# A change to a kernel

A Trainium2 kernel in raw Bass. Each change is traced through the code before it is run; then its result is given, and at the end why.

## The inputs

From the reference program:

~~~python
D_MODEL = 1024
BATCH = 1
SEQ = 256
DEPTH = 2
HEAD_DIM = 64
SWA_HEADS = 6
SWA_KV_HEADS = 2
SWA_WINDOW = 128
SWA_BLOCK = 128
SSD_HEADS = 6
SSD_HEAD_DIM = 64
SSD_D_INNER = SSD_HEADS * SSD_HEAD_DIM
SSD_GROUPS = 2
SSD_STATE = 64
SSD_CONV = 5
SSD_CHUNK = 128
DIFF_HEADS = 4
DIFF_QK_DIM = 32
DIFF_V_DIM = 2 * DIFF_QK_DIM
DIFF_Q_BLOCK = 128
N_ALIBI_HEADS = SWA_HEADS + DIFF_HEADS
A_Q_DIM = SWA_HEADS * HEAD_DIM
A_KV_DIM = SWA_KV_HEADS * HEAD_DIM
SSD_BC_DIM = SSD_GROUPS * SSD_STATE
SSD_CONV_DIM = SSD_D_INNER + 2 * SSD_BC_DIM
SSD_DT_DIM = 2 * SSD_HEADS
DIFF_QK_WIDTH = DIFF_HEADS * 2 * DIFF_QK_DIM
DIFF_V_WIDTH = DIFF_HEADS * DIFF_V_DIM
D_IN = A_Q_DIM + 2 * A_KV_DIM + SSD_D_INNER + SSD_CONV_DIM + SSD_DT_DIM + 2 * DIFF_QK_WIDTH + DIFF_V_WIDTH
D_MIX = A_Q_DIM + SSD_D_INNER + DIFF_V_WIDTH
N_EXPERT_GROUPS = 4
EXPERTS_PER_GROUP = 8
N_EXPERTS = N_EXPERT_GROUPS * EXPERTS_PER_GROUP
EXPERT_TOP_K = 2
D_FF_EXPERT = 512
NORM_EPS = 1e-6
~~~

The reference program's inputs, by name, type and shape:

~~~text
x: float32 [1, 256, 1024]
attn_norm_w: float32 [2, 1024]
w_in: float32 [2, 1024, 2444]
swa_sink: float32 [2, 6]
ssd_conv_w: float32 [2, 5, 640]
ssd_conv_b: float32 [2, 640]
ssd_dt_bias: float32 [2, 2, 6]
ssd_a_log: float32 [2, 2, 6]
ssd_d: float32 [2, 6]
ssd_norm_w: float32 [2, 384]
diff_lambda: float32 [2, 4, 32]
diff_subln_w: float32 [2, 64]
w_out: float32 [2, 1024, 1024]
ffn_norm_w: float32 [2, 1024]
w_router_group: float32 [2, 1024, 4]
b_router_group: float32 [2, 4]
w_router_expert: float32 [2, 1024, 32]
b_router_expert: float32 [2, 32]
w_gate: float32 [2, 32, 1024, 512]
w_up: float32 [2, 32, 1024, 512]
w_down: float32 [2, 32, 512, 1024]
final_norm_w: float32 [1024]
~~~

## The kernel

This version passes the check below. Parts that the changes do not touch are left out, as marked.

~~~python
import math
from contextlib import ExitStack
import concourse.bass as bass
from concourse import mybir
ALU = mybir.AluOpType
ACT = mybir.ActivationFunctionType
AX_X = mybir.AxisListType.X
F32 = mybir.dt.float32
BF16 = mybir.dt.bfloat16
I32 = mybir.dt.int32
P = 128
DEPTH, SEQ, D = 2, 256, 1024
TT = SEQ // P
KC = D // P
EPS = 1e-6
NEG = -1e30
A_H, A_KV, A_D = 6, 2, 64
REP = A_H // A_KV
WINDOW = 128
S_H, S_P, S_N, S_G, TAPS = 6, 64, 64, 2, 5
S_IN = S_H * S_P
S_REP = S_H // S_G
C_H, C_QK, C_V = 4, 32, 64
A_Q, A_K = A_H * A_D, A_KV * A_D
S_CONV = S_IN + 2 * S_G * S_N
CC = S_CONV // P
O_AQ = 0
O_AK = O_AQ + A_Q
O_AV = O_AK + A_K
O_Z = O_AV + A_K
O_XBC = O_Z + S_IN
O_DT = O_XBC + S_CONV
O_CQ = O_DT + 2 * S_H
O_CK = O_CQ + 2 * C_H * C_QK
O_CV = O_CK + 2 * C_H * C_QK
D_IN = O_CV + C_H * C_V
D_MIX = A_Q + S_IN + C_H * C_V
MC = D_MIX // P
SLOPE = [2.0 ** (-8.0 * (i + 1) / (A_H + C_H)) for i in range(A_H + C_H)]
A_SCALE, C_SCALE = A_D ** -0.5, C_QK ** -0.5
W_IN_PIECES = [(O_XBC, 512), (O_XBC + 512, O_CK - O_XBC - 512), (O_AQ, O_AV), (O_AV, O_XBC - O_AV), (O_CK, D_IN - O_CK)]
W_OUT_PIECES = [(0, 512), (512, 512)]
OUT_ROWS = MC // 2
PIECES = len(W_IN_PIECES) + len(W_OUT_PIECES)
PW = 512
NG, EPG = 4, 8
NE = NG * EPG
FF = 512
FC = FF // P
SLOTS = 32
NQ = P // SLOTS
GQ, DQ = FF // NQ, D // NQ
MORE = SEQ // SLOTS - 1
HALF = KC // 2
SUM_ORDER = (0, 2, 3, 1)
CHUNK = KC * PW
RING, LATE, REACH = 8, 3, 7
EDGES = (0, NE - 1)
WEIGHTS = ([("in", n) for n in range(len(W_IN_PIECES))] + [("out", n) for n in range(len(W_OUT_PIECES))]
           + [(part, e) for e in range(NE) for part in (("front", "back", "down") if e in EDGES else ("gate", "up", "down"))])
PLACE = {c: n for n, c in enumerate(WEIGHTS)}
ALL = [(li, part, n) for li in range(DEPTH) for part, n in WEIGHTS]
K_AN, K_FN, K_CW, K_CB = 0, KC, 2 * KC, 2 * KC + CC * TAPS
NCOL = K_CB + CC
ROWS = 32 + 2 * S_H
R_SN = 0
R_SL = R_SN + S_IN
R_D = R_SL + C_V
R_DTB = R_D + S_H
R_AL = R_DTB + 2 * S_H
R_SK = R_AL + 2 * S_H
R_LP = R_SK + A_H
R_LI = R_LP + 4 * C_QK
R_RB = R_LI + 2
NROW = R_RB + NG + NE
ORDER = """
# ... lines 77 to 86 left out
STEPS = [(name, *map(int, index)) for name, *index in (step.split(".") for step in ORDER.split())]
ON_PE = {"xT", "rs", "xbc", "dt", "cq", "aq", "ak", "cum", "xs", "cb", "cumT", "rows", "aS", "cS", "y", "vz", "pT", "ck", "cv", "oa", "od",
         "yT", "cT", "outA", "outB", "fT", "lg", "seed", "cnt", "rank", "ov"}
ON_DVE = {"xc2", "wt", "cnt", "sq", "xbc", "cq", "aq", "ak", "ck", "par", "lam", "dt", "dta", "conv", "silu", "cum", "xdt", "seg", "row", "sc", "nm", "y", "zs", "ybn", "ycn", "sd", "rs2",
          "lg", "route", "rank", "ov"}
ON_ACT = {"sq", "rs", "par", "lam", "dta", "cumT", "silu", "row", "sc", "vz", "zs", "pT", "cv", "oa", "od", "yT", "cT",
          "xT", "xs", "cb", "sa", "xn2", "route"}
def shared(step):
    return step[0] == "fT"
def on(engine, step):
    if engine == "pe":
        return step[0] in ON_PE
    if shared(step):
        return (step[1] % 2 == 0) == (engine == "act")
    return step[0] in (ON_DVE if engine == "dve" else ON_ACT)
COUNT = {e: {} for e in ("pe", "act", "dve")}
# ... lines 103 to 106 left out
def piece_of(step):
    kind = step[0]
    if kind in ("outA", "outB"):
        return len(W_IN_PIECES) + (kind == "outB")
    return {"xbc": int(step[-1] == 4), "dt": 1, "cq": 1, "aq": 2, "ak": 2, "vz": 3, "ck": 4, "cv": 4}.get(kind)
USERS = [[step for step in COUNT["pe"] if piece_of(step) == n] for n in range(PIECES)]
FREED_BY = [steps[-1] for steps in USERS]
HT_USERS = [step for step in COUNT["pe"] if piece_of(step) in range(len(W_IN_PIECES))]
LATE_FREED_BY = [("y", S_H - 1), ("outB", NQ - 1), ("lg",)]
def freed_when(li, part, n):
    if part in ("in", "out"):
        return (li, 0, PE_PLACE[FREED_BY[n if part == "in" else len(W_IN_PIECES) + n]])
    return (li, 1 + n, {"front": 0, "down": 2}.get(part, 1))
# ... lines 120 to 133 left out
        when = freed_when(li, part, n)
        free.append((when, pick[1], (li, part, n)))
    return slot_of, held_by
PE_PLACE = {step: i for i, step in enumerate(COUNT["pe"])}
SLOT_OF, HELD_BY = place_chunks()
TRANSFERS = {c: 2 if c[1] in ("front", "back") else 1 for c in ALL}
USES = {c: TRANSFERS[c] + sum(TRANSFERS[b] for b in ALL[:i] if SLOT_OF[b] == SLOT_OF[c]) for i, c in enumerate(ALL)}
def reader(step):
    if shared(step):
        return "act" if step[1] % 2 == 0 else "dve"
    return "dve" if step[0] in ("xbc", "cq", "aq", "ak", "ck", "dt", "cum", "sc", "y", "lg", "cnt", "rank", "ov") else "act"
PE_STEPS = list(COUNT["pe"])
FIRST_OUT = PE_STEPS.index(("outA", 0))
AT = {step: i for i, step in enumerate(STEPS)}
HEAD = [i % A_KV * REP + i // A_KV for i in range(A_H)]
def tenants(step):
    if step[0] == "aS":
        return [("sc", A_KV * step[1] + i) for i in range(A_KV)]
    if step[0] == "cS":
        return [("sc", A_H + 4 * step[1] + i) for i in range(4)]
    if step[0] == "rows":
        return [("row", 2 * step[1] + 1, d) for d in range(2)]
    return [step]
def read_at(tenant):
    at = AT[tenant]
    if tenant[0] == "pT" and tenant[1] >= 2:
        h = tenant[1]
        at = max(at, AT["oa", min(h // 2 - 1, 2)] if h < A_H + 2 else AT["od", h - A_H - 2])
    return at
BANK, HELD = {}, {}
_held_by = {}
for _i, _s in enumerate(PE_STEPS):
    if _s[0] == "seed":
        continue
    for _t in tenants(_s):
# ... lines 169 to 172 left out
        else:
            _b = min(range(0 if _i < FIRST_OUT else 4, 8), key=lambda k: (read_at(_held_by[k]) if k in _held_by else -1, k))
        BANK[_t] = _b
        if _b in _held_by and _s[0] != "outB":
            HELD.setdefault(_s, []).append(_held_by[_b])
        _held_by[_b] = _t
def build_encoder(nc, x_in, cols, rows, w_in, w_out, w_router, w_gate, w_up, w_down, final_w, out):
    with ExitStack() as ctx:
        def sem(name):
            return ctx.enter_context(nc.semaphore(name))
        base = [-(-nc.sbuf_base // 64) * 64]
        def sb(name, shape, dt=F32, at=None):
            size = math.prod(shape[1:]) * (2 if dt == BF16 else 4)
            here = at[0] if at is not None else base[0]
            t = nc.alloc_sbuf_tensor_at(name, shape, dt, offset=here)
            (at if at is not None else base)[0] = here + -(-size // 64) * 64
            return t
        scratch = [base[0]]
# ... lines 191 to 194 left out
        fnk = sb("fnk", [P, KC])
        rowp = sb("rowp", [P, NROW])
        ident = sb("ident", [P, P])
        upto = sb("upto", [P, P])
        since = sb("since", [P, P])
        before = sb("before", [P, P])
        ones = sb("ones", [P, P])
        smask = sb("smask", [P, 2, P])
        dist = sb("dist", [P, TT * P + P])
        distw = sb("distw", [P, TT * P + P])
        iota = sb("iota", [P, SEQ + SLOTS])
        tie = sb("tie", [P, NE])
        prior = sb("prior", [1, 2])
        more = sb("more", [1, 2 * NE + 1], I32)
        ring = sb("ring", [P, RING + LATE, CHUNK])
        late = [base[0] - (LATE - i) * CHUNK * 4 for i in range(LATE)]
        arena = late[2]
        q = [late[0]]
        xn = sb("xn", [P, TT, D], at=q)
        xtok = sb("xtok", [P, TT, S_IN], at=q)
        xc = sb("xc", [P, CC, SEQ], at=q)
        assert q[0] <= late[1]
        q = [late[0]]
        xdt = sb("xdt", [P, 2, TT, S_IN], at=q)
        CBs = [sb("CBs0", [P, TT, SEQ], at=q)]
        q = [late[0] + 4 * (TT * D + TT * S_IN)]
        E = [sb(f"E{i}", [P, 3, P], at=q) for i in range(2)]
# ... lines 222 to 225 left out
        mixT = hT
        aqT = sb("aqT", [P, REP, SEQ], at=q)
        akT = sb("akT", [P, SEQ], at=q)
        cqT = sb("cqT", [P, 2, SEQ], at=q)
# ... lines 230 to 232 left out
        PAD = SEQ + TAPS - 1
# ... lines 234 to 239 left out
        cv = sb("cv", [P, TT, C_H * C_V], at=m)
        pbuf = [sb(f"pbuf{i}", [P, TT, SEQ], at=m) for i in range(3)]
        ptb = [sb(f"ptb{i}", [P, TT, SEQ], at=m) for i in range(2)]
        tmp = sb("tmp", [P, S_IN], at=m)
        st = sb("st", [P, 32], at=m)
        root = sb("root", [P, 4 * TT], at=m)
        root_row = sb("root_row", [P, SEQ], at=m)
        dts = sb("dts", [P, TT, 2 * S_H], at=m)
        dta = sb("dta", [P, TT, ROWS], at=m)
        sp = sb("sp", [P, 4, TT * 2 * S_H], at=m)
        cum = sb("cum", [P, TT, 3, 2 * S_H], at=m)
        den = sb("den", [P, 14, TT], at=m)
        nmx = sb("nmx", [P, 3, 14, TT], at=m)
        aneg = sb("aneg", [P, 2 * S_H], at=m)
        taps = sb("taps", [P, CC * (TAPS + 1)], at=m)
        nsink = sb("nsink", [P, A_H], at=m)
        lam = sb("lam", [P, 4], at=m)
        lpt = sb("lpt", [P, 2, C_QK], at=m)
        slw = sb("slw", [P, C_V], at=m)
        q = [arena]
        squares = sb("squares", [P, TT, D], at=q)
        hT2 = sb("hT2", [P, KC, SEQ], at=q)
        assert q[0] <= base[0]
        m2 = [base[0]]
        xh = sb("xh", [P, TT, D], at=m2)
# ... lines 265 to 278 left out
        R = sb("R", [P, TT, NE], at=m2)
        W = sb("W", [P, TT, NE], at=m2)
# ... lines 281 to 294 left out
        ps = [ctx.enter_context(nc.psum_tensor(f"ps{i}", [P, 512], F32)) for i in range(8)]
        b_prep, b_gate, b_places, b_y = ps[4], ps[5], ps[6], ps[7]
        done = {e: sem(f"{e}_step_done") for e in ("pe", "act", "dve")}
        consts_ready, x_loaded, params_ready, router_ready = sem("consts_ready"), sem("x_loaded"), sem("params_ready"), sem("router_ready")
        more_cleared, ident_ready = sem("more_cleared"), sem("ident_ready")
        head_landed = sem("head_landed")
        landed = [sem(f"landed{i}") for i in range(RING + LATE)]
        names = ("prep_ready", "gather_mm", "xg_ready", "places_mm", "places_copied", "front_mm", "hidden_mm", "tanh_ready", "actT_ready",
                 "down_mm", "y_copied", "combined")
        M = {n: sem(n) for n in names}
        V = {n: sem("extra_" + n) for n in names}
        bank_summed, last_down_half = sem("bank_summed"), sem("last_down_half")
        sums_read_dve, sums_read_act = sem("sums_read_dve"), sem("sums_read_act")
        final_act, final_dve, fw_loaded, stored = sem("final_act"), sem("final_dve"), sem("fw_loaded"), sem("stored")
        NCONST = 20
        def nth(li, who, *steps):
            return li * len(COUNT[who]) + max(COUNT[who][step] for step in steps)
        def chunk(li, part, n):
            slot = SLOT_OF[li, part, n]
            return slot, landed[slot], 16 * USES[li, part, n]
        def gate_half(li, e):
            return 0 if e in EDGES else int(chunk(li, "gate", e)[0] > chunk(li, "up", e)[0]) * GQ
        def passes_before(eng, e):
            return eng.value_load(more[0:1, NE + e:NE + e + 1], min_val=0, max_val=DEPTH * 2 * SEQ // SLOTS)
        def extra_passes(eng, e):
            return eng.value_load(more[0:1, e:e + 1], min_val=0, max_val=MORE)
        left_at = {}
        block = ctx.enter_context(nc.Block())
        @block.sync
        def _(sp_):
            x_v = x_in.rearrange("o (t p) d -> p (o t) d", p=P)
            sp_.dma_start(x[:, :, :], x_v).then_inc(x_loaded, 16)
            def load(li, part, n):
                slot, signal, _ = chunk(li, part, n)
                to = ring[:, slot, :]
                if part == "in":
                    c0, w = W_IN_PIECES[n]
                    to = to[:, 0:KC * w].rearrange("p (k n) -> p k n", k=KC)
                    src = w_in[li, :, c0:c0 + w].rearrange("(k p) n -> p k n", p=P)
                    if n == 0:
                        sp_.dma_start(to[:, 0:HALF, :], src[:, 0:HALF, :]).then_inc(head_landed, 16)
                        to, src = to[:, HALF:, :], src[:, HALF:, :]
                elif part == "out":
                    to = to.rearrange("p (c n) -> p c n", c=OUT_ROWS)
                    src = w_out[li, n * OUT_ROWS * P:(n + 1) * OUT_ROWS * P, :].rearrange("(c p) n -> p c n", p=P)
                elif part == "down":
                    src = w_down[li, n, :, :].rearrange("(p c) d -> p (c d)", c=FC)
                    if n == NE - 1:
                        half = FC // 2 * D
                        sp_.dma_start(to[:, 0:half], src[:, 0:half]).then_inc(last_down_half, 16)
                        to, src = to[:, half:], src[:, half:]
                elif part in ("gate", "up"):
                    src = (w_gate if part == "gate" else w_up)[li, n, :, :].rearrange("(p k) f -> p (k f)", k=KC)
                else:
                    k0 = HALF * FF * (part == "back")
                    for h, w in enumerate((w_gate, w_up)):
                        src = w[li, n, :, :].rearrange("(p k) f -> p (k f)", k=KC)[:, k0:k0 + HALF * FF]
                        sp_.dma_start(to[:, h * HALF * FF:(h + 1) * HALF * FF], src).then_inc(signal, 16)
                    return
                sp_.dma_start(to, src).then_inc(signal, 16)
            def wait_freed(li, holder):
                if holder[0] == "late":
# ... lines 357 to 371 left out
            def load_params(li):
                sp_.dma_start(colp[:, :], cols[li, :, :]).then_inc(params_ready, 16)
                sp_.dma_start(rowp[:, :], rows[li, :].partition_broadcast(P)).then_inc(params_ready, 16)
            def load_router(li):
                sp_.dma_start(wr[:, :, :], w_router[li, :, :].rearrange("(k p) n -> p k n", p=P)).then_inc(router_ready, 16)
                for b in range(KC):
                    sp_.dma_start(fnk[b::KC, :], cols[li, :, K_FN + b:K_FN + b + 1].rearrange("(k a) o -> a (k o)", k=KC),
                                  allow_slow_non_contiguous=True
                                  ).then_inc(router_ready, 16)
# ... lines 381 to 402 left out
        def _(pool):
            g = nc.gpsimd
            n = [0]
            def put(ins):
                n[0] += 1
                ins.then_inc(consts_ready, 1)
            def sync():
                pool.wait_ge(consts_ready, n[0])
            g.memset(more[:, :], 0).then_inc(more_cleared, 1)
            g.memset(ident[:, :], 0.0).then_inc(ident_ready, 1)
            pool.wait_ge(ident_ready, 1)
            g.affine_select(out=ident[:, :], in_=ident[:, :], compare_op=ALU.not_equal, fill=1.0, base=0,
                            pattern=[[-1, P]], channel_multiplier=1).then_inc(ident_ready, 1)
            for t in (upto, since, before, ones):
                put(g.memset(t[:, :], 1.0))
            put(g.memset(smask[:, :, :], -NEG))
            put(g.memset(prior[:, :], 0.0))
            put(g.iota(dist[:, :], pattern=[[-1, TT * P + P]], base=P, channel_multiplier=1,
                       allow_small_or_imprecise_dtypes=True))
            put(g.iota(iota[:, :], pattern=[[1, SEQ + SLOTS]], base=0, channel_multiplier=0,
                       allow_small_or_imprecise_dtypes=True))
            put(g.iota(tie[:, :], pattern=[[-1, NE]], base=64, channel_multiplier=0,
                       allow_small_or_imprecise_dtypes=True))
            sync()
            row = [[1, P]]
            back = [[-1, P]]
            put(g.affine_select(out=upto[:, :], in_=upto[:, :], compare_op=ALU.is_ge, fill=0.0, base=0,
                                pattern=row, channel_multiplier=-1))
            put(g.affine_select(out=since[:, :], in_=since[:, :], compare_op=ALU.is_ge, fill=0.0, base=0,
                                pattern=back, channel_multiplier=1))
            put(g.affine_select(out=before[:, :], in_=before[:, :], compare_op=ALU.is_ge, fill=0.0, base=-1,
                                pattern=row, channel_multiplier=-1))
            put(g.affine_select(out=smask[:, 0, :], in_=smask[:, 0, :], compare_op=ALU.is_ge, fill=NEG, base=0,
                                pattern=row, channel_multiplier=-1))
            put(g.affine_select(out=smask[:, 1, :], in_=smask[:, 1, :], compare_op=ALU.is_ge, fill=NEG, base=0,
                                pattern=back, channel_multiplier=1))
            put(g.tensor_scalar(distw[:, :], dist[:, :], -1.0, None, ALU.mult))
            sync()
            wide, ediw = [[-1, TT * P + P]], [[1, TT * P + P]]
            put(g.affine_select(out=distw[:, :], in_=distw[:, :], compare_op=ALU.is_ge, fill=0.0, base=P,
                                pattern=wide, channel_multiplier=1))
            put(g.affine_select(out=dist[:, :], in_=dist[:, :], compare_op=ALU.is_ge, fill=0.0, base=-P,
                                pattern=ediw, channel_multiplier=-1))
            sync()
            put(g.tensor_tensor(dist[:, :], dist[:, :], distw[:, :], ALU.add))
            sync()
            put(g.affine_select(out=distw[:, :], in_=dist[:, :], compare_op=ALU.is_ge, fill=NEG, base=P + WINDOW,
                                pattern=wide, channel_multiplier=1))
            sync()
            put(g.affine_select(out=distw[:, :], in_=distw[:, :], compare_op=ALU.is_ge, fill=NEG, base=WINDOW - P,
                                pattern=ediw, channel_multiplier=-1))
            assert n[0] == NCONST
        @block.tensor
        def _(pe):
            mm, tr = nc.tensor.matmul, nc.tensor.transpose
            pe.wait_ge(ident_ready, 2)
            def gather(S, picks):
                for t in range(TT):
                    for j in range(NQ):
                        last = mm(b_prep[j * SLOTS:(j + 1) * SLOTS, 0:DQ], picks[:, t, :], xh[:, t, j * DQ:(j + 1) * DQ],
                                  start=(t == 0), stop=(t == TT - 1))
                last.then_inc(S["gather_mm"], 1)
            def places(S, weighted):
                for t in range(TT):
                    last = tr(b_places[:, t * P:(t + 1) * P], weighted[:, t, :], ident[:, :])
                last.then_inc(S["places_mm"], 1)
            def hidden(S, tokens, li, e):
                if e in EDGES:
                    for half, part in enumerate(("front", "back")):
# ... lines 472 to 474 left out
                        for k in range(HALF):
                            for j in range(NQ):
                                o = k * FF + j * GQ
                                last = mm(b_gate[j * SLOTS:(j + 1) * SLOTS, 0:2 * GQ], tokens[:, half * HALF + k, :],
                                          both[:, :, o:o + GQ], start=(half + k == 0), stop=(half == 1 and k == HALF - 1))
                        last.then_inc(S["hidden_mm" if half else "front_mm"], 1)
                    return
                (a, a_signal, a_count), (b, b_signal, b_count) = chunk(li, "gate", e), chunk(li, "up", e)
# ... lines 483 to 505 left out
            def combine(S, places_, y):
                for t in range(TT):
                    for j in range(NQ):
                        r = slice(j * SLOTS, (j + 1) * SLOTS)
                        last = mm(ps[j][:, t * DQ:(t + 1) * DQ], places_[r, t, :], y[r, :],
                                  start=False, stop=False, skip_group_check=True)
                last.then_inc(S["combined"], 1)
            for li in range(DEPTH):
                def piece(n, step=None):
                    part = ("in", n) if n < len(W_IN_PIECES) else ("out", n - len(W_IN_PIECES))
                    slot, signal, count = chunk(li, *part)
                    if n == 0 and step == HT_USERS[0]:
                        pe.wait_ge(head_landed, 16 * (li + 1))
                    elif step is None or step == USERS[n][0]:
                        pe.wait_ge(signal, count)
                    if part[0] == "out":
                        return ring[:, slot, :].rearrange("p (c n) -> p c n", c=OUT_ROWS)
                    return ring[:, slot, 0:KC * W_IN_PIECES[n][1]].rearrange("p (k n) -> p k n", k=KC)
# ... lines 524 to 527 left out
                for s in steps:
# ... lines 529 to 587 left out
                    elif kind == "cum":
                        pe.wait_ge(consts_ready, NCONST)
                        pe.wait_ge(done["dve"], nth(li, "dve", ("dta",)))
                        for t in range(TT):
# ... lines 592 to 629 left out
                    elif kind == "aS":
                        pe.wait_ge(done["dve"], nth(li, "dve", ("aq", s[1]), ("ak",)))
                        for t in range(TT):
                            for g in range(A_KV):
# ... lines 634 to 636 left out
                    elif kind == "cS":
                        pe.wait_ge(done["dve"], nth(li, "dve", ("cq", s[1]), ("ck", s[1])))
                        for t in range(TT):
                            for i in range(4):
# ... lines 641 to 660 left out
                    elif kind == "od":
                        h = s[1]
                        pe.wait_ge(done["act"], nth(li, "act", ("pT", A_H + h), ("cv",)))
                        for t in range(TT):
                            for kc in range(TT):
# ... lines 666 to 788 left out
        def _(act):
            A = nc.scalar.activation
# ... lines 791 to 793 left out
            def act_tanh(S, li, e, n):
                act.wait_ge(S["hidden_mm"], n)
                o = gate_half(li, e)
                A(th[:, :], b_gate[:, o:o + GQ], ACT.Tanh, scale=0.5).then_inc(S["tanh_ready"], 1)
            def y_copy(S, y, n):
                act.wait_ge(S["down_mm"], n)
                A(y[:, :], b_y[:, 0:DQ], ACT.Copy).then_inc(S["y_copied"], 1)
            def places_copy(S, to, n):
                act.wait_ge(S["places_mm"], n)
                A(to[:, :, :].rearrange("p t c -> p (t c)"), b_places[:, 0:SEQ], ACT.Copy).then_inc(S["places_copied"], 1)
            for li in range(DEPTH):
                if li > 0:
                    act.wait_ge(sums_read_dve, 2 * li)
                for s in STEPS:
# ... lines 808 to 836 left out
                    elif kind == "par":
                        act.wait_ge(params_ready, (li + 1) * 16 * 2)
                        last = A(aneg[:, :], rowp[:, R_AL:R_AL + 2 * S_H], ACT.Exp)
                    elif kind == "lam":
                        act.wait_ge(done["dve"], nth(li, "dve", ("par",)))
                        last = A(lam[:, 2:4], lam[:, 0:2], ACT.Exp)
                    elif kind == "dta":
                        act.wait_ge(done["dve"], nth(li, "dve", ("dt",)))
                        last = A(sp[:, 2, :], sp[:, 1, :], ACT.Exp)
                    elif kind == "silu":
                        act.wait_ge(done["dve"], nth(li, "dve", ("conv", s[1]), *([("silu", s[1] - 1)] if s[1] else [])))
# ... lines 848 to 852 left out
                    elif kind == "vz":
                        act.wait_ge(done["dve"], nth(li, "dve", ("sq",)))
                        last = A(vz[:, s[1], :], bank[:, :], ACT.Copy, scale=root[:, TT + s[1]:TT + s[1] + 1])
                    elif kind == "cv":
                        act.wait_ge(done["dve"], nth(li, "dve", ("sq",)))
                        for t in range(TT):
                            last = A(cv[:, t, :], bank[:, t * C_H * C_V:(t + 1) * C_H * C_V], ACT.Copy, scale=root[:, TT + t:TT + t + 1])
                    elif kind == "zs":
                        act.wait_ge(done["dve"], nth(li, "dve", *(("silu", c) for c in range(CC)), *([("zs", 0)] if s[1] else [])))
                        last = A(tmp[:, :], vz[:, s[1], A_K:], ACT.Tanh, scale=0.5)
                    elif kind == "cumT":
                        last = A(cumT[0:ROWS, :, :].rearrange("p d t -> p (d t)"), bank[0:ROWS, :], ACT.Copy)
                    elif kind == "row":
                        _, h, d = s
                        act.wait_ge(done["dve"], nth(li, "dve", ("seg", h, d)))
                        seg_rows, off = ps[BANK["row", h | 1, d]], h % 2 * SEQ + (1 - d) * P
                        A(E[d][:, 1, :], seg_rows[:, off:off + P], ACT.Exp, bias=cum[:, d, 2, d * S_H + h:d * S_H + h + 1])
                        last = A(E[d][:, 0:3:2, :], E[d][:, 0:3:2, :], ACT.Exp)
                    elif kind == "sc":
                        u = s[1]
                        act.wait_ge(done["dve"], nth(li, "dve", ("sc", u)))
                        pb = pbuf[u % 3]
                        for t in range(TT):
                            last = A(pb[:, t, :], pb[:, t, :], ACT.Exp, bias=nmx[:, 1, u, t:t + 1],
                                     scale=A_SCALE if u < A_H else C_SCALE, accum_out=den[:, u, t:t + 1])
                        if u < A_H:
                            last = A(nmx[:, 2, u, :], nmx[:, 1, u, :], ACT.Exp, bias=rowp[:, R_SK + HEAD[u]:R_SK + HEAD[u] + 1])
                    elif kind == "pT":
                        h = s[1]
                        if h >= 2:
                            if h < A_H:
                                act.wait_ge(done["pe"], nth(li, "pe", ("oa", h // 2 - 1)))
                            elif h < A_H + 2:
                                act.wait_ge(done["pe"], nth(li, "pe", ("oa", 2)))
                            else:
                                act.wait_ge(done["pe"], nth(li, "pe", ("od", h - A_H - 2)))
                        last = A(ptb[h % 2][:, :, :].rearrange("p a b -> p (a b)"), bank[:, :], ACT.Copy)
                    elif kind == "oa":
                        act.wait_ge(done["pe"], nth(li, "pe", *HT_USERS))
                        for h in HEAD[A_KV * s[1]:A_KV * s[1] + A_KV]:
                            half = slice(h % 2 * A_D, (h % 2 + 1) * A_D)
                            last = A(mixT[half, h // 2, :], bank[half, 0:SEQ], ACT.Copy)
                    elif kind == "od":
                        last = A(yc[:, :, s[1] * C_V:(s[1] + 1) * C_V],
                                 bank[:, 0:TT * C_V].rearrange("p (t v) -> p t v", t=TT), ACT.Copy)
                    elif kind == "yT":
                        act.wait_ge(done["pe"], nth(li, "pe", *HT_USERS))
                        last = A(mixT[:, REP:2 * REP, s[1] * P:(s[1] + 1) * P],
                                 bank[:, 0:S_IN].rearrange("p (c t) -> p c t", c=S_IN // P), ACT.Copy)
                    elif kind == "cT":
                        act.wait_ge(done["pe"], nth(li, "pe", *HT_USERS))
                        last = A(mixT[:, 2 * REP:MC, :].rearrange("p c t -> p (c t)"), bank[:, :], ACT.Copy)
                    elif kind == "fT":
                        if s[1] == 0:
                            act.wait_ge(router_ready, (li + 1) * 16 * (1 + KC))
                        for a in range(2):
                            k = 2 * s[1] + a
                            last = A(hT2[:, k, :], bank[:, a * SEQ:(a + 1) * SEQ], ACT.Copy, scale=fnk[:, k:k + 1])
                    elif kind == "route":
                        act.wait_ge(done["dve"], nth(li, "dve", ("wt",)))
                        A(ga[:, 3, :, :], ga[:, 0, :, :], ACT.Exp)
                        last = A(gs[:, 5, :], gs[:, 4, :], ACT.Exp)
                    last.then_inc(done["act"], 1)
                first = li * NE
# ... lines 917 to 930 left out
                    y_copy(M, ysb, n)
                    if e + 1 < NE:
                        places_copy(M, PwT[(e + 1) % 2], n + 1)
                for j in (2, 3):
                    act.wait_ge(bank_summed, NQ * li + SUM_ORDER.index(j) + 1)
                    A(x[:, :, j * DQ:(j + 1) * DQ], ps[j][:, :].rearrange("p (t c) -> p t c", t=TT), ACT.Copy).then_inc(sums_read_act, 1)
            act.drain()
            A(xh[:, 0, D // 2:], x[:, 0, D // 2:], ACT.Square, accum_out=part[:, 0, 1:2])
            A(xh[:, 1, D // 2:], x[:, 1, D // 2:], ACT.Square, accum_out=part[:, 1, 1:2]).then_inc(final_act, 1)
        @block.vector
        def _(dve):
            v = nc.vector
            dve.wait_ge(x_loaded, 16)
            def rsqrt(s, n, scale):
                val, y, a, b = (s[:, i * n:(i + 1) * n] for i in range(4))
                dve.drain()
                v.tensor_scalar(val, val, scale, EPS, ALU.mult, ALU.add)
                dve.drain()
                v.tensor_scalar(a.bitcast(I32), val.bitcast(I32), 1, None, ALU.logical_shift_right)
                dve.drain()
                v.tensor_scalar(y.bitcast(I32), a.bitcast(I32), -1.0, 1597463007.0, ALU.mult, ALU.add)
                for _ in range(3):
                    dve.drain()
                    v.tensor_tensor(a, y, y, ALU.mult)
                    dve.drain()
                    v.scalar_tensor_tensor(b, a, -0.5, val, ALU.mult, ALU.mult)
                    dve.drain()
                    last = v.scalar_tensor_tensor(y, b, 1.5, y, ALU.add, ALU.mult)
                return last
            RANK0 = iota[:, 1:1 + SLOTS]
            def pick(picks, rank, e, S):
                both = [P, TT, SLOTS]
                return v.tensor_tensor(picks[:, :, :], rank.unsqueeze(1).broadcast_to(both),
                                       R[:, :, e:e + 1].broadcast_to(both), ALU.is_equal).then_inc(S["prep_ready"], 1)
            def weigh(weighted, picks, e, S):
                four = [P, TT, NQ, SLOTS]
                return v.tensor_tensor(weighted[:, :, :].rearrange("p t (j s) -> p t j s", j=NQ),
                                       picks[:, :, :].unsqueeze(2).broadcast_to(four),
                                       W[:, :, e:e + 1].unsqueeze(3).broadcast_to(four), ALU.mult).then_inc(S["prep_ready"], 1)
            def prep(picks, weighted, rank, e, S):
                pick(picks, rank, e, S)
                dve.drain()
                weigh(weighted, picks, e, S)
            def activate(S, li, e, n):
                dve.wait_ge(S["tanh_ready"], n)
                o = gate_half(li, e)
                v.scalar_tensor_tensor(th[:, :], th[:, :], 1.0, b_gate[:, o:o + GQ], ALU.add, ALU.mult)
                dve.drain()
                v.scalar_tensor_tensor(th[:, :], th[:, :], 0.5, b_gate[:, GQ - o:2 * GQ - o], ALU.mult, ALU.mult)
                dve.drain()
                v.transpose(actT[:, :].rearrange("p (c s) -> p c s", c=FC), th[:, :].rearrange("p (q c) -> p c q", c=FC)
                            ).then_inc(S["actT_ready"], 1)
            def tokens_ready(S, to, n):
                dve.wait_ge(S["gather_mm"], n)
                v.transpose(to[:, :, :], b_prep[:, 0:DQ].rearrange("p (q k) -> p k q", k=KC))
                dve.drain()
                v.tensor_tensor(to[:, :, :], to[:, :, :], fnw[:, :].unsqueeze(2).broadcast_to([P, KC, SLOTS]), ALU.mult
                                ).then_inc(S["xg_ready"], 1)
            for li in range(DEPTH):
                if li > 0:
                    dve.wait_ge(sums_read_act, 2 * li)
                for s in STEPS:
# ... lines 993 to 999 left out
                    if kind == "sq":
                        v.scalar_tensor_tensor(xn[:, 0, :], x[:, 0, :], 1.0, x[:, 0, :], ALU.mult, ALU.mult,
                                               accum_out=root[:, 0:1])
                        dve.wait_ge(done["act"], nth(li, "act", ("sq",)))
                        last = rsqrt(root, TT, 1.0 / D)
                    elif kind == "sd":
                        cs = slice((NQ - 1) * DQ, D)
                        for t in range(TT):
                            last = v.scalar_tensor_tensor(squares[:, t, cs], xh[:, t, cs], 1.0, xh[:, t, cs], ALU.mult, ALU.mult,
                                                          accum_out=part[:, t, NQ - 1:NQ])
                    elif kind == "rs2":
                        dve.wait_ge(done["act"], nth(li, "act", ("sa", NQ - 2)))
                        v.tensor_reduce(st2[:, 0:TT], part[:, :, :], AX_X, ALU.add)
                        last = rsqrt(st2, TT, 1.0 / D)
                    elif kind == "xc2":
                        j = s[1]
                        cs = slice(j * DQ, (j + 1) * DQ)
                        dve.wait_ge(done["pe"], nth(li, "pe", ("outB", j)))
                        last = v.tensor_tensor(xh[:, :, cs], ps[j][:, :].rearrange("p (t c) -> p t c", t=TT), x[:, :, cs], ALU.add)
                    elif kind == "par":
                        dve.wait_ge(consts_ready, NCONST)
                        dve.wait_ge(done["act"], nth(li, "act", ("par",)))
                        v.tensor_scalar(taps[:, :], colp[:, K_CW:NCOL], 0.5, None, ALU.mult)
                        v.tensor_scalar(nsink[:, :], rowp[:, R_SK:R_SK + A_H], -1.0, None, ALU.mult)
                        v.memset(dta[:, :, :], 0.0)
                        v.memset(xpad[:, :, 0:TAPS // 2], 0.0)
                        v.memset(xpad[:, :, TAPS // 2 + SEQ:], 0.0)
                        v.tensor_scalar(slw[:, :], rowp[:, R_SL:R_SL + C_V], rowp[:, R_LI + 1:R_LI + 2], None, ALU.mult)
                        lp = rowp[:, R_LP:R_LP + 4 * C_QK].rearrange("p (a b d) -> p a b d", a=2, b=2)
                        v.tensor_tensor(lpt[:, :, :], lp[:, :, 0, :], lp[:, :, 1, :], ALU.mult)
                        dve.drain()
                        v.tensor_scalar(aneg[:, :], aneg[:, :], -1.0, None, ALU.mult)
                        dve.drain()
                        last = v.tensor_reduce(lam[:, 0:2], lpt[:, :, :], AX_X, ALU.add)
                    elif kind in ("xbc", "cq", "aq", "ak", "ck"):
                        dve.wait_ge(done["act"], nth(li, "act", ("rs",)))
                        to = {"xbc": lambda c: xpad[:, c, TAPS // 2:TAPS // 2 + SEQ], "cq": lambda c: cqT[:, c, :],
                              "aq": lambda c: aqT[:, c, :], "ak": lambda: akT[:, :], "ck": lambda c: ckT[:, c, :]}[kind](*s[1:])
                        last = v.tensor_tensor(to, bank[:, 0:SEQ], root_row[:, :], ALU.mult)
                    elif kind == "dt":
                        n = 2 * S_H
                        z, a, b, c = (sp[:, i, :] for i in range(4))
                        for t in range(TT):
                            v.scalar_tensor_tensor(sp[:, 0, t * n:(t + 1) * n], bank[:, t * n:(t + 1) * n], root[:, TT + t:TT + t + 1],
                                                   rowp[:, R_DTB:R_DTB + n], ALU.mult, ALU.add)
                        dve.drain()
                        last = v.scalar_tensor_tensor(a, z, -1.0, z, ALU.mult, ALU.min)
                    elif kind == "conv":
                        c = s[1]
                        k, kb = c * TAPS, CC * TAPS + c
                        v.tensor_scalar(xc[:, c, :], xpad[:, c, 0:SEQ], taps[:, k:k + 1], taps[:, kb:kb + 1], ALU.mult, ALU.add)
# ... lines 1051 to 1062 left out
                    elif kind == "lam":
                        dve.wait_ge(done["act"], nth(li, "act", ("lam",)))
                        last = v.tensor_scalar(lam[:, 0:1], lam[:, 3:4], lam[:, 2:3], rowp[:, R_LI:R_LI + 1],
                                    ALU.subtract, ALU.subtract)
                    elif kind == "dta":
                        dve.wait_ge(done["act"], nth(li, "act", ("dta",)))
                        n = 2 * S_H
                        z, a, u, c = (sp[:, i, :] for i in range(4))
                        v.tensor_scalar(a, u, 2.0, None, ALU.add)
                        dve.drain()
                        v.reciprocal(a, a)
# ... lines 1074 to 1107 left out
                    elif kind == "seg":
# ... lines 1109 to 1115 left out
                        for t in range(TT):
                            o = h % 2 * SEQ + t * P
                            last = v.scalar_tensor_tensor(E[d][:, 2 * t, :], seg_rows[:, o:o + P], cum[:, t, 0, c:c + 1],
                                                          smask[:, d, :], ALU.add, ALU.min)
                    elif kind == "row":
                        dve.wait_ge(done["act"], nth(li, "act", s))
# ... lines 1122 to 1133 left out
                    elif kind == "y":
                        h = s[1]
                        hs = slice(h * S_P, (h + 1) * S_P)
                        last = v.scalar_tensor_tensor(yb[:, :, hs], xtok[:, :, hs], rowp[:, R_D + h:R_D + h + 1],
                                                      bank[:, 0:TT * S_P].rearrange("p (t i) -> p t i", t=TT), ALU.mult, ALU.add)
                    elif kind == "sc":
                        u = s[1]
                        dve.wait_ge(done["pe"], nth(li, "pe", ("aS", u // A_KV) if u < A_H else ("cS", (u - A_H) // 4)))
                        if u >= 3:
                            w = u - 3
                            if w < A_H:
                                dve.wait_ge(done["pe"], nth(li, "pe", ("pT", w)))
                            elif (w - A_H) % 2 == 0:
                                dve.wait_ge(done["pe"], nth(li, "pe", ("pT", A_H + (w - A_H) // 2)))
                        pb = pbuf[u % 3]
                        table, slope = ((distw, SLOPE[HEAD[u]] / A_SCALE) if u < A_H
                                        else (dist, SLOPE[A_H + (u - A_H) // 2] / C_SCALE))
                        for t in range(TT):
                            o = P * (1 - t)
                            v.scalar_tensor_tensor(pb[:, t, :], table[:, o:o + SEQ], slope, bank[:, t * SEQ:(t + 1) * SEQ],
                                                   ALU.mult, ALU.add)
                        dve.drain()
                        v.reduce_max(nmx[:, 0, u, :], pb[:, :, :], AX_X)
                        if u < A_H:
                            dve.drain()
                            last = v.tensor_scalar(nmx[:, 1, u, :], nmx[:, 0, u, :], -A_SCALE, nsink[:, HEAD[u]:HEAD[u] + 1],
                                                   ALU.mult, ALU.min)
                        else:
                            dve.drain()
                            last = v.tensor_scalar(nmx[:, 1, u, :], nmx[:, 0, u, :], -C_SCALE, None, ALU.mult)
                    elif kind == "nm":
                        h = s[1]
                        if h < A_H:
                            u = h
                            dve.wait_ge(done["act"], nth(li, "act", ("sc", u)))
                            v.tensor_tensor(den[:, u, :], den[:, u, :], nmx[:, 2, u, :], ALU.add)
                            dve.drain()
                            v.reciprocal(den[:, u, :], den[:, u, :])
                            dve.drain()
                            for t in range(TT):
                                last = v.tensor_scalar(pbuf[u % 3][:, t, :], pbuf[u % 3][:, t, :], den[:, u, t:t + 1], None, ALU.mult)
                        else:
                            u = A_H + 2 * (h - A_H)
                            dve.wait_ge(done["act"], nth(li, "act", ("sc", u + 1)))
                            p0, p1 = pbuf[u % 3], pbuf[(u + 1) % 3]
                            v.reciprocal(den[:, u:u + 2, :], den[:, u:u + 2, :])
                            dve.drain()
                            v.tensor_scalar(den[:, u + 1, :], den[:, u + 1, :], lam[:, 0:1], None, ALU.mult)
                            for t in range(TT):
                                v.tensor_scalar(p0[:, t, :], p0[:, t, :], den[:, u, t:t + 1], None, ALU.mult)
                            dve.drain()
                            for t in range(TT):
                                last = v.scalar_tensor_tensor(p0[:, t, :], p1[:, t, :], den[:, u + 1, t:t + 1], p0[:, t, :],
                                                              ALU.mult, ALU.add)
                    elif kind == "ybn":
                        v.scalar_tensor_tensor(yb[:, :, :], yb[:, :, :], 0.5, vz[:, :, A_K:], ALU.mult, ALU.mult)
                        for t in range(TT):
                            dve.drain()
                            v.scalar_tensor_tensor(tmp[:, :], yb[:, t, :], 1.0, yb[:, t, :], ALU.mult, ALU.mult,
                                                   accum_out=st[:, t:t + 1])
                        rsqrt(st, TT, 1.0 / S_IN)
                        dve.drain()
                        for t in range(TT):
                            last = v.scalar_tensor_tensor(yb[:, t, :], yb[:, t, :], st[:, TT + t:TT + t + 1],
                                                          rowp[:, R_SN:R_SN + S_IN], ALU.mult, ALU.mult)
                    elif kind == "ycn":
                        dve.wait_ge(done["act"], nth(li, "act", *(("od", h) for h in range(C_H))))
# ... lines 1201 to 1224 left out
                        def first_key(vals, top, score, key, k):
                            for t in range(TT):
                                v.scalar_tensor_tensor(score[:, t, :], vals[:, t, :], top[:, t:t + 1], tie[:, 0:k], ALU.is_equal, ALU.mult)
                            dve.drain()
                            v.reduce_max(key, score, AX_X)
                            dve.drain()
# ... lines 1231 to 1327 left out
def kernel(**inputs):
# ... lines 1329 to 1343 left out
    aq = w_in[:, :, O_AQ:O_AK].reshape(DEPTH, D, A_KV, REP, A_D).transpose(0, 1, 3, 2, 4).reshape(DEPTH, D, A_Q)
# ... lines 1345 to 1349 left out
    for name, v in given.items():
        v = np.ascontiguousarray(v)
        arrays[f"in_{name}"] = v
        args.append(nc.dram_tensor(f"in_{name}", v.shape, mybir.dt.from_np(v.dtype), kind="ExternalInput").ap())
    args.append(nc.dram_tensor("out", (1, SEQ, D), F32, kind="ExternalOutput").ap())
# ... lines 1355 to 1357 left out
~~~

## The check

Each version is built for the chip and then run in the instruction-level simulator with its race detector on. The run must end, and the outputs must be finite and agree with the reference within bounds. A version can fail by a data race, a semaphore race, a deadlock, NaN or inf, wrong values, a read of memory that it has not written, or a refusal by the build. The simulator fills memory that was never written with NaN and refuses most reads of bytes that still belong to an earlier tile.

## Change 1, to the kernel above

~~~diff
--- before.py
+++ after.py
@@ -205,6 +205,7 @@
         iota = sb("iota", [P, SEQ + SLOTS])
         tie = sb("tie", [P, NE])
         prior = sb("prior", [1, 2])
+        qscale = sb("qscale", [P, REP + 2])
         more = sb("more", [1, 2 * NE + 1], I32)
         ring = sb("ring", [P, RING + LATE, CHUNK])
         late = [base[0] - (LATE - i) * CHUNK * 4 for i in range(LATE)]
@@ -249,7 +250,8 @@
         sp = sb("sp", [P, 4, TT * 2 * S_H], at=m)
         cum = sb("cum", [P, TT, 3, 2 * S_H], at=m)
         den = sb("den", [P, 14, TT], at=m)
-        nmx = sb("nmx", [P, 3, 14, TT], at=m)
+        low = sb("low", [P, 14, TT], at=m)
+        sunk = sb("sunk", [P, A_H, TT], at=m)
         aneg = sb("aneg", [P, 2 * S_H], at=m)
         taps = sb("taps", [P, CC * (TAPS + 1)], at=m)
         nsink = sb("nsink", [P, A_H], at=m)
@@ -873,10 +875,9 @@
                         act.wait_ge(done["dve"], nth(li, "dve", ("sc", u)))
                         pb = pbuf[u % 3]
                         for t in range(TT):
-                            last = A(pb[:, t, :], pb[:, t, :], ACT.Exp, bias=nmx[:, 1, u, t:t + 1],
-                                     scale=A_SCALE if u < A_H else C_SCALE, accum_out=den[:, u, t:t + 1])
+                            last = A(pb[:, t, :], pb[:, t, :], ACT.Exp, bias=low[:, u, t:t + 1], scale=-1.0, accum_out=den[:, u, t:t + 1])
                         if u < A_H:
-                            last = A(nmx[:, 2, u, :], nmx[:, 1, u, :], ACT.Exp, bias=rowp[:, R_SK + HEAD[u]:R_SK + HEAD[u] + 1])
+                            last = A(sunk[:, u, :], low[:, u, :], ACT.Exp, bias=rowp[:, R_SK + HEAD[u]:R_SK + HEAD[u] + 1])
                     elif kind == "pT":
                         h = s[1]
                         if h >= 2:
@@ -940,6 +941,12 @@
         @block.vector
         def _(dve):
             v = nc.vector
+            for half in range(2):
+                r = slice(half * A_D, (half + 1) * A_D)
+                for c in range(REP):
+                    v.memset(qscale[r, c:c + 1], A_SCALE / SLOPE[HEAD[A_KV * c + half]])
+                for c in range(2):
+                    v.memset(qscale[r, REP + c:REP + c + 1], C_SCALE / SLOPE[A_H + 2 * c + half])
             dve.wait_ge(x_loaded, 16)
             def rsqrt(s, n, scale):
                 val, y, a, b = (s[:, i * n:(i + 1) * n] for i in range(4))
@@ -1035,7 +1042,11 @@
                         dve.wait_ge(done["act"], nth(li, "act", ("rs",)))
                         to = {"xbc": lambda c: xpad[:, c, TAPS // 2:TAPS // 2 + SEQ], "cq": lambda c: cqT[:, c, :],
                               "aq": lambda c: aqT[:, c, :], "ak": lambda: akT[:, :], "ck": lambda c: ckT[:, c, :]}[kind](*s[1:])
-                        last = v.tensor_tensor(to, bank[:, 0:SEQ], root_row[:, :], ALU.mult)
+                        if kind in ("aq", "cq"):
+                            q0 = s[1] + (REP if kind == "cq" else 0)
+                            last = v.scalar_tensor_tensor(to, bank[:, 0:SEQ], qscale[:, q0:q0 + 1], root_row[:, :], ALU.mult, ALU.mult)
+                        else:
+                            last = v.tensor_tensor(to, bank[:, 0:SEQ], root_row[:, :], ALU.mult)
                     elif kind == "dt":
                         n = 2 * S_H
                         z, a, b, c = (sp[:, i, :] for i in range(4))
@@ -1146,27 +1157,20 @@
                             elif (w - A_H) % 2 == 0:
                                 dve.wait_ge(done["pe"], nth(li, "pe", ("pT", A_H + (w - A_H) // 2)))
                         pb = pbuf[u % 3]
-                        table, slope = ((distw, SLOPE[HEAD[u]] / A_SCALE) if u < A_H
-                                        else (dist, SLOPE[A_H + (u - A_H) // 2] / C_SCALE))
+                        if u < A_H:
+                            table, slope, least = distw, SLOPE[HEAD[u]], nsink[:, HEAD[u]:HEAD[u] + 1]
+                        else:
+                            table, slope, least = dist, SLOPE[A_H + (u - A_H) // 2], -NEG
                         for t in range(TT):
                             o = P * (1 - t)
-                            v.scalar_tensor_tensor(pb[:, t, :], table[:, o:o + SEQ], slope, bank[:, t * SEQ:(t + 1) * SEQ],
-                                                   ALU.mult, ALU.add)
-                        dve.drain()
-                        v.reduce_max(nmx[:, 0, u, :], pb[:, :, :], AX_X)
-                        if u < A_H:
-                            dve.drain()
-                            last = v.tensor_scalar(nmx[:, 1, u, :], nmx[:, 0, u, :], -A_SCALE, nsink[:, HEAD[u]:HEAD[u] + 1],
-                                                   ALU.mult, ALU.min)
-                        else:
-                            dve.drain()
-                            last = v.tensor_scalar(nmx[:, 1, u, :], nmx[:, 0, u, :], -C_SCALE, None, ALU.mult)
+                            last = v.tensor_tensor_reduce(pb[:, t, :], bank[:, t * SEQ:(t + 1) * SEQ], table[:, o:o + SEQ], -slope, least,
+                                                          ALU.add, ALU.min, low[:, u, t:t + 1])
                     elif kind == "nm":
                         h = s[1]
                         if h < A_H:
                             u = h
                             dve.wait_ge(done["act"], nth(li, "act", ("sc", u)))
-                            v.tensor_tensor(den[:, u, :], den[:, u, :], nmx[:, 2, u, :], ALU.add)
+                            v.tensor_tensor(den[:, u, :], den[:, u, :], sunk[:, u, :], ALU.add)
                             dve.drain()
                             v.reciprocal(den[:, u, :], den[:, u, :])
                             dve.drain()
~~~

### Trace

1. Hunks in order.
   - `qscale` [P, 5] F32 is added in the `base` chain before `more`, taking 64 bytes after rounding.
   - In chain `m`, `nmx` is replaced by `low` [P, 14, TT] and `sunk` [P, A_H, TT].
   - ACT `sc` reads `low` with scale -1.0 and writes `sunk`.
   - DVE gets ten memsets into `qscale`, ahead of the `x_loaded` wait.
   - DVE `aq` and `cq` multiply by a `qscale` column as well as `root_row`.
   - DVE `sc` becomes two `tensor_tensor_reduce` calls. The max, the negation and their drains go.
   - DVE `nm` adds `sunk`.
   - No semaphore, bank or step changes.

2. Space.
   - `nmx` took 3*14*2*4 = 336, rounded to 384 bytes. `low` takes 112, rounded to 128, and `sunk` takes 48, rounded to 64. The `m` chain shrinks by 192 bytes.
   - The `base` chain grows by 64 bytes: 5*4 = 20, rounded.
   - `late` and `arena` are computed from `base` after `ring`, so overlays inside the ring keep their relative places. `assert q[0] <= late[1]` and `assert q[0] <= base[0]` compare values that shift together.
   - The start of `m` and part of the chains are left out, so no total can be formed. Growth is at most 64 bytes on any chain.

3. Do shifted `m` tenants meet a new neighbour in `m2`? `aneg`, `taps`, `nsink`, `lam`, `lpt` and `slw` move down 192 bytes relative to `m`.
   - At layer 1, ACT enters after `act.wait_ge(sums_read_dve, 2 * li)` and DVE after `dve.wait_ge(sums_read_act, 2 * li)`. Those follow the bank sums, hence the last expert's matmuls.
   - In the other direction, `xh` is written at `xc2`, which waits for `outB`. That depends on the mixer results, after the sinks, lambdas and taps were used.
   - No printed line leaves a stale reader. The exact `m2` neighbours are left out.

4. Who writes `qscale` before its first read?
   - Half 0 covers partitions 0:64 and half 1 covers 64:128. Columns 0, 1, 2 come from the REP loop and 3, 4 from `REP + c`. All 5 columns and 128 rows are filled.
   - The first reader is `aq` or `cq` on the same engine. The Trainium skill's VectorE page warns that queue order alone does not make a same-engine read-after-write safe.
   - `aq` and `cq` wait on ACT `rs`, which supplies the inverse root produced by `sq`. `sq` ends in `rsqrt`, whose first line is `dve.drain()`, followed by more drains. The memsets are ahead of all of them. Ordered.

5. Does each scale reach the right head?
   - For `aq`, the host transpose `(0, 1, 3, 2, 4)` places REP outside A_KV. Chunk c holds head c in rows 0:64 and head 3+c in rows 64:128.
   - HEAD = [0, 3, 1, 4, 2, 5]. c=0 gives HEAD[0]=0 and HEAD[1]=3; c=1 gives 1 and 4; c=2 gives 2 and 5. These agree.
   - `tenants(("aS", c))` gives u = 2c + g, and `sc` uses `SLOPE[HEAD[u]]`, the same number.
   - For `cq`, chunk c has four 32-row pieces, u = 6 + 4c + i. `sc` takes `SLOPE[A_H + (u - A_H) // 2]`, index 6 + 2c + i//2. `qscale` uses 6 + 2c + half, and rows 32i have half = i//2. c=1, i=3 gives 9 for both.
   - The operand slices of `cS` are partly left out. The widths and the four tenants fit 32-row pieces.

6. Is the algebra the same?
   - Before: exp(A_SCALE*(bank + table*slope/A_SCALE) - m), that is A_SCALE*s + slope*table.
   - Now the bank holds s*A_SCALE/slope, and pb = -slope*(bank + table) = -(A_SCALE*s + slope*table). The operand order reads as a scale of `-slope`, an initial value `least`, an add, then a min.
   - `low` = min(-sink, min pb) = -max(sink, scores), which is what the old max and `ALU.min` with `nsink` gave. ACT then forms exp(-pb + low).
   - `sunk` = exp(low + sink), the former `nmx[:, 2]` with the same `R_SK + HEAD[u]` column.
   - The differential heads start from `-NEG` = 1e30, which any unmasked score beats.

7. Masked places: `distw` holds -1e30, so pb = 1e30*slope. For the smallest window-head slope in use the magnitude is still far above any score and below fp32's limit. It cannot win the min, and exp of the large negative is 0. Each row keeps its diagonal, so no denominator is empty. The largest query scale, for slope 2^-8, is 0.177*256, about 45, harmless in fp32.

8. Are the operands legal?
   - `tensor_tensor_reduce` takes one PSUM tensor (`bank`), one SBUF tensor (`table`) and an SBUF output. The Trainium skill's PSUM page allows one PSUM tensor input on VectorE, and pointer scalars do not count.
   - `least` is a [P, 1] pointer for window heads and an fp32 immediate otherwise. `-slope` is an immediate. Whether the builder takes a pointer there is not printed.
   - `aq` and `cq` read PSUM `bank` and SBUF `root_row` with a [P, 1] pointer, the form already used by `dt`.
   - Memsets at partition 64 start on a quadrant. No instruction has two SBUF tensors in different quadrants.

9. Does ACT see both halves of `low` and `pb`? For u=0, t=0 and t=1 write `low[:, 0, 0:1]` and `low[:, 0, 1:2]`. The increment sits on the t=1 instruction. VectorE's queue is strict FIFO, and the increment rides on the engine instruction. ACT waits `nth(li, "dve", ("sc", u))`. The second call reads nothing from the first, and it writes no bytes that the first reads or writes, so no drain is needed between them.

10. Buffer reuse.
    - u=3 reuses `pbuf[0]` after `("pT", 0)` on PE; u=13 gives w=10, even, and waits for `("pT", 8)`. For w=7, `nm` on DVE was the last reader, and `sc` at u=9, before it in `ORDER`, has waited for `("pT", 6)` on PE, which follows that `nm`.
    - At layer 1, `low` is rewritten after layer 0's ACT reads, which the `nm` waits on ACT `sc` already cover.

11. Did another step lean on the removed drains?
    - `nsink` is now read by the first instruction of `sc`. It was written in `par`, which has two `dve.drain()` calls after that write.
    - `nm` begins with a wait on ACT `sc`, which followed DVE `sc`. `lam` is read behind the drain after `reciprocal`.
    - `ybn` reads `yb` and `conv` reads `xpad` with no drain in their printed first lines. `conv` normally has no `sc` before it in data order, so something in the common lines or `ORDER` must serve it.
    - Those lines are left out. This remains the open risk, a possible same-engine race at `ybn`, with no printed line showing it.

12. Weighing: layout, values, operands and writers all close. The riskiest new access is the ACT read of `low` and `pb`, closed by `act.wait_ge(done["dve"], nth(li, "dve", ("sc", u)))`; for `qscale` the drains in `rsqrt` do it. What stays open is the loss of drains between `y` and `ybn`, and the pointer operand of the reduce. The forecast is that the version passes.

Verdict before the run: it passes the check (chance of passing: 77 in 100).

### Result

The version passed the check. It also gave the right result on a Trainium2 chip.

## Why change 1 passed

A near version failed with a data race:

~~~text
RaceCondition: Serialization hazard (Pool instruction with Q7 core 4 writing SBUF partitions 64-79 then Pool instruction with Q7 core 0 writing SBUF partitions 64-79): the earlier instruction is Pool instruction #17 and engine Pool is only synchronized with Pool instructions through #6 when the current instruction issues; two Q7 cores both reading, or both writing, the same 16 SBUF partitions at the same time can corrupt data and hang the Pool engine (seen on trn2 hardware). Make the Pool engine wait for the earlier instruction's completion before it issues the current one.
Earlier instruction:
[cut]
~~~

From that version to this one:

~~~diff
--- before.py
+++ after.py
@@ -309,5 +309,5 @@
         sums_read_dve, sums_read_act = sem("sums_read_dve"), sem("sums_read_act")
         final_act, final_dve, fw_loaded, stored = sem("final_act"), sem("final_dve"), sem("fw_loaded"), sem("stored")
-        NCONST = 20 + 2 * (REP + 2)
+        NCONST = 20
         def nth(li, who, *steps):
             return li * len(COUNT[who]) + max(COUNT[who][step] for step in steps)
@@ -426,10 +426,4 @@
             put(g.iota(tie[:, :], pattern=[[-1, NE]], base=64, channel_multiplier=0,
                        allow_small_or_imprecise_dtypes=True))
-            for half in range(2):
-                r = slice(half * A_D, (half + 1) * A_D)
-                for c in range(REP):
-                    put(g.memset(qscale[r, c:c + 1], A_SCALE / SLOPE[HEAD[A_KV * c + half]]))
-                for c in range(2):
-                    put(g.memset(qscale[r, REP + c:REP + c + 1], C_SCALE / SLOPE[A_H + 2 * c + half]))
             sync()
             row = [[1, P]]
@@ -948,4 +942,10 @@
         def _(dve):
             v = nc.vector
+            for half in range(2):
+                r = slice(half * A_D, (half + 1) * A_D)
+                for c in range(REP):
+                    v.memset(qscale[r, c:c + 1], A_SCALE / SLOPE[HEAD[A_KV * c + half]])
+                for c in range(2):
+                    v.memset(qscale[r, REP + c:REP + c + 1], C_SCALE / SLOPE[A_H + 2 * c + half])
             dve.wait_ge(x_loaded, 16)
             def rsqrt(s, n, scale):
~~~

The easiest place to break is the fill of `qscale` in two partition halves. The near version did it on Pool: `put(g.memset(qscale[r, c:c + 1], ...))`, after full-width memsets and iotas and before `sync()`. The message names core 4, then core 0, both writing partitions 64-79. Core 0 on 64-79 fits a half-1 memset starting at 64, since the Q7 cores are counted from the operand's start partition. Core 4 on 64-79 fits an instruction starting at 0 and wider than 64 rows, likely one of the memsets or iotas before it. The cut message does not name the pair. Pool was synchronized only through #6 while the earlier one was #17. The rule that two cores must not write the same 16 partitions unsynchronized comes from the message.

This version issues `v.memset(qscale[r, c:c + 1], ...)` on VectorE, so no Q7 core takes part, and `NCONST` is 20, not 30. The printed Pool work all starts at partition 0, so core k keeps its partitions. The fill reaches its readers `aq` and `cq` on the same engine behind the drains in `rsqrt`, run by `sq`; they wait for ACT `rs`. The skill's VectorE page says queue order alone would not make that read safe.

The trace in hindsight. The forecast was right. Step 4 decided it: VectorE writes and reads `qscale`, with the `dve.drain()` calls of `rsqrt` between. Recounted: ten memsets, 384 against 192 bytes, `HEAD` as stated, index 9 for the last differential head. The trace did not ask what the engine choice avoids, which the near version shows. Step 11's doubt about drains before `ybn` rested on left-out lines; the simulator found no race there, and the chip run gave the right result, which is not proof of ordering. Step 8's doubt about a pointer `least` is settled: the build takes it. Step 6 guessed the operand meaning from the argument order, and correct values bear it out.

To carry over. When constants are filled over partition ranges that do not start at 0, check which engine does it: on Pool, a start at 64 puts core 0 on partitions that core 4 serves in full-width instructions, so a completion wait or an explicit drain is needed between them. If the fill goes to VectorE instead, find the drain or wait before its first VectorE read.
